# A change to a kernel

A Trainium2 kernel in raw Bass. Each change is traced through the code before it is run; then its result is given, and at the end why.

## The inputs

From the reference program:

~~~python
D_MODEL = 2048
BATCH = 1
SEQ = 256
DEPTH = 1
DEC_BATCH = 8
DEC_SEQ = 1
PAST_LEN = 2048
PAGE_SIZE = 128
N_MEM = 256
CHUNK = 128
GMLP_GROUPS = 6
GMLP_GROUP_DIM = 128
GMLP_WIDTH = GMLP_GROUPS * GMLP_GROUP_DIM
POOL_WINDOWS = (2, 4, 8, 16)
POOL_GROUPS = len(POOL_WINDOWS)
POOL_GROUP_DIM = 192
POOL_WIDTH = POOL_GROUPS * POOL_GROUP_DIM
POOL_STATE = max(POOL_WINDOWS) - 1
XA_HEADS = 4
XA_HEAD_DIM = 128
XA_WIDTH = XA_HEADS * XA_HEAD_DIM
N_BRANCHES = 3
IN_WIDTH = 2 * GMLP_WIDTH + POOL_WIDTH + XA_WIDTH + N_BRANCHES * D_MODEL
SPLITS = (GMLP_WIDTH, 2 * GMLP_WIDTH, 2 * GMLP_WIDTH + POOL_WIDTH,
          2 * GMLP_WIDTH + POOL_WIDTH + XA_WIDTH)
N_EXPERT_GROUPS = 4
EXPERTS_PER_GROUP = 8
N_EXPERTS = N_EXPERT_GROUPS * EXPERTS_PER_GROUP
TOP_K = 2
D_EXPERT = 512
EPS = 1e-6
kernel_name = "hybrid_gmlp_pool_memxattn_hmoe_step"
_drawn_inputs = setup_inputs
def setup_inputs(seed: int = 0) -> dict:
    key = jax.random.key(seed)
    ks = iter(jax.random.split(key, 48))
    f32 = jnp.float32
    def nrm(shape, scale):
        return jax.random.normal(next(ks), shape, f32) * scale
    def gain(shape):
        return 1.0 + 0.05 * jax.random.normal(next(ks), shape, f32)
    G, E = N_EXPERT_GROUPS, EXPERTS_PER_GROUP
    return {
        "x_prompt": nrm((BATCH, SEQ, D_MODEL), 1.0),
        "x_sample": nrm((DEC_BATCH, DEC_SEQ, D_MODEL), 1.0),
        "mem_prompt": nrm((BATCH, N_MEM, D_MODEL), 1.0),
        "cache_mem_k": nrm((DEPTH, DEC_BATCH, N_MEM, XA_HEADS, XA_HEAD_DIM), 1.0),
        "cache_mem_v": nrm((DEPTH, DEC_BATCH, N_MEM, XA_HEADS, XA_HEAD_DIM), 1.0),
        "state_pool": nrm((DEPTH, DEC_BATCH, POOL_STATE, POOL_WIDTH), 1.0),
        "g_mix": gain((DEPTH, D_MODEL)),
        "w_in": nrm((DEPTH, D_MODEL, IN_WIDTH), D_MODEL ** -0.5),
        "ln_v_g": gain((DEPTH, GMLP_WIDTH)),
        "ln_v_b": nrm((DEPTH, GMLP_WIDTH), 0.02),
        "w_s": nrm((DEPTH, GMLP_GROUPS, CHUNK, CHUNK), CHUNK ** -0.5),
        "b_s": gain((DEPTH, GMLP_GROUPS, CHUNK)),
        "w_pool": nrm((DEPTH, POOL_GROUPS, POOL_GROUP_DIM, POOL_GROUP_DIM), POOL_GROUP_DIM ** -0.5),
        "pool_scale": gain((DEPTH, POOL_WIDTH)),
        "g_mem": gain((DEPTH, D_MODEL)),
        "w_mkv": nrm((DEPTH, D_MODEL, 2 * XA_WIDTH), D_MODEL ** -0.5),
        "w_br_a": nrm((DEPTH, GMLP_WIDTH, D_MODEL), GMLP_WIDTH ** -0.5),
        "w_br_b": nrm((DEPTH, POOL_WIDTH, D_MODEL), POOL_WIDTH ** -0.5),
        "w_br_c": nrm((DEPTH, XA_WIDTH, D_MODEL), XA_WIDTH ** -0.5),
        "w_o": nrm((DEPTH, D_MODEL, D_MODEL), D_MODEL ** -0.5),
        "g_ffn": gain((DEPTH, D_MODEL)),
        "w_rg": nrm((DEPTH, D_MODEL, G), D_MODEL ** -0.5),
        "b_rg": nrm((DEPTH, G), 0.01),
        "w_re": nrm((DEPTH, G, D_MODEL, E), D_MODEL ** -0.5),
        "b_re": nrm((DEPTH, G, E), 0.01),
        "w_gate": nrm((DEPTH, G, E, D_MODEL, D_EXPERT), D_MODEL ** -0.5),
        "w_up": nrm((DEPTH, G, E, D_MODEL, D_EXPERT), D_MODEL ** -0.5),
        "w_down": nrm((DEPTH, G, E, D_EXPERT, D_MODEL), D_EXPERT ** -0.5),
        "g_final": gain((D_MODEL,)),
    }
def setup_inputs(seed=0):
    import zlib
    import numpy as np
    out = dict(_drawn_inputs(seed))
    spreads = {}
    factors = {'ln_v_b': 2.935, 'b_re': 8.39}
    for name, (base, spread) in spreads.items():
        noise = np.random.default_rng([zlib.crc32(name.encode()), seed]).standard_normal(out[name].shape)
        drawn = base * np.exp(spread * noise) if base else spread * noise
        out[name] = __import__('jax').numpy.asarray(drawn.astype(out[name].dtype))
    for name, factor in factors.items():
        out[name] = (out[name] * factor).astype(out[name].dtype)
    return out
~~~

## The kernel

This version passes the check below. Parts that the changes do not touch are left out, as marked.

~~~python
import concourse.bass as bass
from concourse import mybir
from contextlib import ExitStack
F32 = mybir.dt.float32
F32R = mybir.dt.float32r
I32 = mybir.dt.int32
ALU = mybir.AluOpType
ACT = mybir.ActivationFunctionType
AX = mybir.AxisListType
P = 128
D = 2048
KT = D // P
TP, TS = 256, 8
T = TP + TS
TILES = ((0, P), (P, P), (TP, TS))
# ... lines 16 to 18 left out
BW = GG * P
# ... lines 20 to 24 left out
NX = NG * NE
DE = 512
EPS = 1e-6
SCALE = float(DH) ** -0.5
CAP = 32
EPR = 4
ROUNDS = NX // EPR
CHUNK = 4096
CC = CHUNK // KT
# ... lines 34 to 38 left out
Z_COLS = (768, 1024, 1280, 2304, 2560, 1536, 1792, 2048, 0, 256, 512)
GATE_COL = 2816
# ... lines 41 to 51 stand in the diff
    _n += count
    return _n - count
# ... lines 54 to 72 left out
A_LT = _span(1)
A_POS = _span(1)
A_E = _n
AUX, TURN = 5, 4
# ... lines 77 to 83 stand in the diff
POOL_IN = ((0, 1), (0, 1, 2), (1, 2), (3, 4), (3, 4, 5), (4, 5))
N_PB = sum(len(ks) for ks in POOL_IN)
def branch_kernel(nc, io, outs):
    (x_prompt, x_sample, x_cols, mem_prompt, mem_cols, k_cols, cache_v, state_cols, gain_cols, dense_units, ln_v_g, ln_v_b,
     w_s_cols, b_s, pool_blocks, pool_scale, w_rg, b_rg, w_re, b_re, expert_chunks, g_final) = io
    (y_prompt, y_sample, new_k, new_v, new_st_p, new_st_s, new_gv) = outs
    ctx = ExitStack()
    with ctx:
        def sb(name, n, dt=F32):
            return ctx.enter_context(nc.sbuf_tensor(name, [P, n], dt))
        def sem(name):
            return ctx.enter_context(nc.semaphore(name))
        arena = -(-nc.sbuf_base // 32) * 32
        ring = sb("ring", 4 * CHUNK + P)
        x_all = sb("x_all", 3 * D)
        trunk = sb("trunk", 3 * KT * T)
        side = sb("side", 17424)
        ident = sb("ident", P)
        small = sb("small", 304)
        npass_i = sb("npass_i", 1, I32)
        bank = [ctx.enter_context(nc.psum_tensor(f"bank{i}", [P, 512], F32)) for i in range(8)]
        def view(t, at, *dims):
            n = 1
            for d in dims:
                n *= d
            v = t[:, at:at + n]
            if len(dims) == 1:
                return v
            names = "abc"[:len(dims)]
            pat = f"p ({' '.join(names)}) -> p {' '.join(names)}"
            return v.rearrange(pat, **dict(zip(names, dims)))
# ... lines 115 to 125 left out
        at = 0
        xs_rows, squares = view(side, 0, D), view(side, D, D)
# ... lines 128 to 132 left out
        gp = view(side, 2 * 3 * T, 4, T)
        hcol = view(side, 0, HRING, T)
# ... lines 135 to 141 stand in the diff
        diag = view(side, at + 1024, 5, P)
        Pp = [[view(side, at + b * 512 + t * NM, NM) for t in range(2)] for b in range(2)]
# ... lines 144 to 187 left out
        three = [mg_hi_f, mg_lo_f, split_part("xn_hi", TRUNK0, KT * T),
                 split_part("br_hi", SIDE0 + 4096, KT * T), split_part("br_lo", SIDE0 + 4096 + KT * T, KT * T),
                 split_part("xn_lo", CHUNK, KT * T)]
        mg_hi, mg_lo, xn_hi, br_hi, br_lo, xn_lo = [v.rearrange("p (j t) -> p j t", j=KT) for v in three]
        mem_hi = split_part("mem_hi", TRUNK0 + KT * T, KT * NM).rearrange("p (j t) -> p j t", j=KT)
        mem_lo = split_part("mem_lo", TRUNK0 + 2 * KT * T, KT * NM).rearrange("p (j t) -> p j t", j=KT)
# ... lines 194 to 205 stand in the diff
        at += 192
        far = view(side, at, 3, NX)
# ... lines 208 to 233 left out
        thr2 = view(side, at, 9)
# ... lines 235 to 241 stand in the diff
        at += 108
        pos = view(side, at, 3, NX + EPR)
# ... lines 244 to 246 left out
        assert at <= 4096 + 2 * KT * T
        at = 12544 + CHUNK
        wr = view(side, at, KT, 36)
# ... lines 250 to 262 stand in the diff
        gains, gmixc, gmemc, gffnr = view(small, 0, 48), view(small, 0, KT), view(small, 16, KT), view(small, 32, KT)
# ... lines 264 to 276 left out
        dg = view(small, 88, GG, TS)
        rc = view(small, 136, 4, 16)
# ... lines 279 to 285 stand in the diff
            sem("dg0_ready"), sem("xn_done"), sem("xn_hi_done"), sem("xn_ready"), sem("kt_ready"))
        gcol_in, const_in, ln_in, pool_in = sem("gcol_in"), sem("const_in"), sem("ln_in"), sem("pool_w_in")
        state_in, router_in, gfin_in = sem("state_in"), sem("router_in"), sem("gfin_in")
        cache_in = [sem(f"cache{i}_in") for i in range(6)]
        kv_out, gv_out, st_out, y_out = sem("kv_out"), sem("gv_out"), sem("st_out"), sem("y_out")
        z_ready, z_done = sem("z_ready"), sem("z_done")
        aux_ready, aux_done = sem("aux_ready"), sem("aux_done")
        br_ready, merged = sem("br_ready"), sem("merged")
        id_ok, pool_chain, rc_ok = sem("id_ok"), sem("pool_chain"), sem("rc_ok")
        act_chain, dve_chain = sem("act_chain"), sem("dve_chain")
        mem_sqrt, x_sqrt, ln_var, ln_sqrt = sem("mem_sqrt"), sem("x_sqrt"), sem("ln_var"), sem("ln_sqrt")
        ss_zero = sem("ss_zero")
        ln_done, negm_ready, exp_done = sem("ln_done"), sem("negm_ready"), sem("exp_done")
        ck_used, cv_used = sem("ck_used"), sem("cv_used")
        diff_ready, pad_ok = sem("diff_ready"), sem("pad_ok")
        s_ready, dg_ready = sem("s_ready"), sem("dg_ready")
        merge_step = sem("merge_step")
        sq_blk, h_var, h_sqrt, hsq_ready, rows_last, wr_ok, lt_ok, lgt_ready, hsq_done = (
            sem("sq_blk"), sem("h_var"), sem("h_sqrt"), sem("hsq_ready"), sem("rows_last"), sem("wr_ok"),
            sem("lt_ok"), sem("lgt_ready"), sem("hsq_done"))
        lg_ready, ht_ready, ht_done = sem("lg_ready"), sem("ht_ready"), sem("ht_done")
        pads_ok, qp_ready, u_used, ext_ready = sem("pads_ok"), sem("qp_ready"), sem("u_used"), sem("ext_ready")
        wsT_ok, zero_ok = sem("wsT_ok"), sem("zero_ok")
        raw_full = [sem("raw0_full"), sem("raw1_full")]
        hi_done, lo_done, br_split, br_hi_done = sem("hi_done"), sem("lo_done"), sem("br_split"), sem("br_hi_done")
        sp_step, xcol_in = sem("sp_step"), [sem("xcol0_in"), sem("xcol1_in")]
        lg_exp_in, lg_exp = sem("lg_exp_in"), sem("lg_exp")
        acc_ready, x_zero = sem("acc_ready"), sem("x_zero")
        tri_ok, sel_ready, np_ready = sem("tri_ok"), sem("sel_ready"), sem("np_ready")
# ... lines 315 to 321 stand in the diff
            return g * 64 + 16 * ((N_MKV + n) // 2 + 1)
# ... lines 323 to 329 stand in the diff
        def unit_load(sp, m, b):
# ... lines 331 to 333 left out
        def _(sp):
            def next_unit(m):
                if m >= 2:
                    sp.wait_ge(*lo_after(m - 2 - N_MKV))
                unit_load(sp, slice(m, m + 1), m % 2)
# ... lines 339 to 350 left out
            sp.dma_start(xs_rows[0:TS, :], x_sample[:, 0, :]).then_inc(x_in[1], 16)
# ... lines 352 to 359 left out
            for n in range(5 - N_MKV, N_Z + 2):
# ... lines 361 to 376 left out
                if n == 15:
                    values_load(2)
                    values_load(3)
                    sp.wait_ge(aux_ready, A_SS + 1)
# ... lines 381 to 386 left out
            with sp.Fori(0, N_GRP - 1) as g:
                for u in range(2, 10):
                    sp.wait_ge(*lo_after(N_Z + u - 2, g))
                    if u == 6:
                        sp.sem_inc(sp_step, 1)
# ... lines 392 to 405 stand in the diff
                    k = n - N_OUT
# ... lines 407 to 410 left out
                    if k >= 6 and k % 2 == 0:
# ... lines 412 to 417 stand in the diff
            sp.wait_ge(lg_ready, KT // 2 - 2)
            residual(KT - 2)
# ... lines 420 to 442 stand in the diff
                sp.wait_ge(y_final, i + 1)
                if i == 3:
                    sp.wait_ge(ya_final, 1)
                sp.dma_start(y_prompt[0, t * P:(t + 1) * P, cols], acc2[:, t, cols]).then_inc(y_out, 16)
            sp.wait_ge(y_final, 5)
            sp.wait_ge(ya_final, 2)
            sp.dma_start(y_sample[:, 0, :], acc(2, 0, D)).then_inc(y_out, 16)
            sp.wait_ge(y_out, 80)
        @block.gpsimd
        def _(pool):
            nc.gpsimd.memset(ident[:, :], 0.0).then_inc(pool_chain, 1)
            pool.wait_ge(pool_chain, 1)
# ... lines 455 to 460 stand in the diff
            row = lambda a, n: a.rearrange("(o n) -> o n", o=1).to_broadcast([n, a.shape[0]])
            pool.dma_start(wsT, w_s_cols).then_inc(const_in, 16)
            pool.dma_start(bs, b_s[0].rearrange("(o g) i -> o g i", o=1).to_broadcast([P, GG, P])).then_inc(const_in, 16)
            with nc.allow_non_contiguous_dma(reason="a few hundred words of per-channel constants"):
                pool.dma_start(pscale, pool_scale[0].rearrange("(k p) -> p k", p=P)).then_inc(const_in, 16)
                pool.dma_start(w00[0:TS, :], w_s_cols[0:1, :, 0].to_broadcast([TS, GG])).then_inc(const_in, 16)
# ... lines 467 to 483 left out
            pool.wait_ge(aux_ready, A_SO + 1)
            nc.gpsimd.memset(x[:, 2, :], 0.0).then_inc(x_zero, 1)
            pool.wait_ge(ln_done, 1)
            pool.dma_start(new_gv[0, :, 0, :], vN[0:TS, 2, :]).then_inc(gv_out, 16)
# ... lines 488 to 501 left out
            nc.gpsimd.tensor_tensor(wr, wr, gffnr.unsqueeze(2).to_broadcast([P, KT, 36]), ALU.mult).then_inc(wr_ok, 1)
            pool.wait_ge(br_ready, 2 * N_GRP)
# ... lines 504 to 509 stand in the diff
                           allow_small_or_imprecise_dtypes=True).then_inc(tri_ok, 1)
# ... lines 511 to 522 left out
            nc.gpsimd.memset(PwT, 0.0).then_inc(y_ready, 1)
# ... lines 524 to 527 left out
            pool.dma_start(x[S0:S0 + TS, 2, :], x[0:TS, 2, :]).then_inc(acc2_in, 16)
        @block.scalar
        def _(act):
            act.dma_start(gains, gain_cols).then_inc(gcol_in, 16)
            chain = [0]
            def link(ins):
                chain[0] += 1
                ins.then_inc(act_chain, 1)
                act.wait_ge(act_chain, chain[0])
# ... lines 537 to 539 left out
            def hi_piece(b, p):
                js = slice(p * KT // PIECES, (p + 1) * KT // PIECES)
                nc.scalar.activation(w_hi[b][:, js, :], raw[b][:, js, :], ACT.Copy).then_inc(hi_done, 1)
# ... lines 543 to 549 left out
            def mem_high(q):
                act.wait_ge(mem_in[q], 16)
                for j in range(4 * q, 4 * q + 4):
                    nc.scalar.activation(mem_hi[:, j, :], memT[:, j, :], ACT.Copy, scale=gmemc[:, j:j + 1]).then_inc(mem_hi_done, 1)
# ... lines 554 to 601 left out
            def exp_head(hd):
# ... lines 603 to 606 left out
                for t in range(2):
                    ins = nc.scalar.activation(Pp[hd % 2][t],
                                               ps[:, t * NM:(t + 1) * NM], ACT.Exp, bias=negm[:, hd, t:t + 1],
                                               scale=SCALE, accum_out=rs[:, hd, t:t + 1])
# ... lines 611 to 613 left out
            def exp_sample():
                act.wait_ge(negm_ready, 3)
                nc.scalar.activation(Ps, bank[2 + (A_SS + TURN) % AUX][:, 0:NM], ACT.Exp, bias=snegm,
                                     scale=SCALE, accum_out=srs).then_inc(exp_done, 1)
# ... lines 618 to 676 left out
            def branch_high(i):
                j0, j1 = BR_PARTS[i]
                nc.scalar.activation(br_hi[:, j0:j1, :], brT[:, j0:j1, :], ACT.Copy).then_inc(br_hi_done, 1)
# ... lines 680 to 699 left out
            nc.scalar.activation(lgT[64:64 + LG, :], bank[7][64:64 + LG, 0:T], ACT.Copy).then_inc(lgt_ready, 1)
            act.wait_ge(h_var, 1)
            nc.scalar.activation(rh, ssh, ACT.Sqrt, bias=eps_col).then_inc(h_sqrt, 1)
            act.wait_ge(aux_ready, A_O + KT)
            ps = bank[2 + (A_O + KT - 1 + TURN) % AUX]
            act.wait_ge(x_zero, 1)
            nc.scalar.activation(x[0:TS, 2, D - P:D], ps[0:TS, 2 * P:3 * P], ACT.Copy)
            nc.scalar.activation(x[:, 0:2, D - P:D], ps[:, 0:2 * P].rearrange("p (t c) -> p t c", t=2),
                                 ACT.Copy).then_inc(rows_last, 1)
# ... lines 709 to 713 left out
            for t in range(2):
                nc.scalar.activation(acc2[:, t, :], x[:, t, :], ACT.Copy).then_inc(acc_ready, 1)
            act.wait_ge(np_ready, 1)
            npass = act.value_load(npass_i[0:1, 0:1], min_val=1, max_val=9)
            with act.Fori(0, npass) as k:
                with act.Fori(0, ROUNDS) as r:
                    it = k * ROUNDS + r
                    act.wait_ge(e_used, it * CPR + (CREDIT + 8))
# ... lines 722 to 730 stand in the diff
                            if n == 3:
                                break
# ... lines 733 to 744 stand in the diff
                                     bias=ss_most[p0:p1, t:t + 1]).then_inc(f_sqrt, 1)
            act.wait_ge(f_rms, 2)
            nc.scalar.activation(acc2[:, 1, 1024:1536], acc2[:, 1, 1024:1536], ACT.Copy, scale=rx[:, 1:2]).then_inc(ya_final, 1)
            act.wait_ge(f_rms, 3)
            nc.scalar.activation(acc(2, 0, 1536), acc(2, 0, 1536), ACT.Copy, scale=rx[S0:S0 + TS, 2:3]).then_inc(ya_final, 1)
        @block.vector
        def _(dve):
            chain = [0]
            def link(ins):
                chain[0] += 1
                ins.then_inc(dve_chain, 1)
                dve.wait_ge(dve_chain, chain[0])
            def take(job):
                dve.wait_ge(aux_ready, job + 1)
# ... lines 759 to 763 left out
            V.memset(one_d, 1.0 / D).then_inc(pad_ok, 1)
            V.memset(eps_col, EPS).then_inc(ss_zero, 1)
            V.memset(small[:, 288:296], 1.0).then_inc(sq_done, 1)
            V.memset(rx, 1.0).then_inc(merged, 2)
            V.memset(rm, 1.0).then_inc(e_used, CREDIT)
# ... lines 769 to 779 left out
            def root_diag(root, i0, i1):
                link(V.reciprocal(r_all[:, i0:i1], r_all[:, i0:i1]))
                dve.wait_ge(id_ok, 1)
                for i in range(i0, i1):
                    V.tensor_scalar(diag[:, i, :], ident[:, :], r_all[:, i:i + 1], None, ALU.mult).then_inc(dg0_ready, 1)
# ... lines 785 to 1096 left out
            def slot_hot(e0, count):
                V.tensor_tensor(P01, pos[:, :, e0].unsqueeze(3).to_broadcast([P, 3, EPR, CAP]),
                                cidx.unsqueeze(1).unsqueeze(1).to_broadcast([P, 3, EPR, CAP]), ALU.is_equal).then_inc(p_step, 1)
                dve.wait_ge(p_step, count)
            def slot_weights(e0):
                V.tensor_tensor(Pw, P01, combx[:, :, e0].unsqueeze(3).to_broadcast([P, 3, EPR, CAP]), ALU.mult).then_inc(p_ready, 1)
# ... lines 1103 to 1110 left out
            def take_gather(q, base, job):
                dve.wait_ge(aux_ready, base + (A_E + job + 1))
                if q == 1:
                    V.tensor_copy(slot_rms, bank[7 - job % 2][:, 2 * P:2 * P + 1])
                V.tensor_tensor(xgT[:, 2 * q:2 * q + 2, :], bank[7 - job % 2][:, 0:2 * P].rearrange("p (j t) -> p j t", j=2),
                                gffnr[:, 2 * q:2 * q + 2].unsqueeze(2).to_broadcast([P, 2, P]), ALU.mult).then_inc(aux_done, 1)
# ... lines 1117 to 1126 left out
            for p1, t0, t1 in ((P, 0, 2), (TS, 2, 3)):
                n = t1 - t0
                hot = ohg[0:p1, t0:t1].unsqueeze(3).to_broadcast([p1, n, NG, NE])
                V.tensor_tensor(comb[0:p1, t0:t1], hot, esel[0:p1, t0:t1].unsqueeze(2).to_broadcast([p1, n, NG, NE]),
# ... lines 1131 to 1137 stand in the diff
            npass = dve.value_load(npass_i[0:1, 0:1], min_val=1, max_val=9)
            with dve.Fori(0, npass) as k:
                with dve.Fori(0, ROUNDS) as r:
                    it = k * ROUNDS + r
                    def add(n, job):
                        for t, (p0, p1, _, _) in enumerate(ACC):
                            dve.wait_ge(aux_ready, it * JPR + (A_E + job + t + 1))
                            xv = acc(t, n * 512, (n + 1) * 512)
                            V.tensor_tensor(xv, xv, bank[7 - (job + t) % 2][p0:p1, :], ALU.add).then_inc(aux_done, 1)
# ... lines 1147 to 1149 left out
                    dve.wait_ge(acc2_in, 16)
                    for t, (p0, p1, _, _) in enumerate(ACC):
                        dve.wait_ge(aux_ready, it * JPR + (A_E + JOB_LATE + t + 1))
                        V.tensor_copy(acc(t, 3 * 512, D), bank[2 + t][p0:p1, :]).then_inc(aux_done, 1)
                    dve.wait_ge(aux_ready, it * JPR + (A_E + JOB_PW + 1))
                    V.tensor_copy(PwT, bank[7 - JOB_PW % 2][:, 0:T]).then_inc(aux_done, 1)
                    slot_hot(bass.ds(r * EPR + EPR, EPR), k * (ROUNDS + 1) + (r + 2))
                    slot_weights(bass.ds(r * EPR + EPR, EPR))
                    dve.wait_ge(silu_done, it + 1)
                    dve.wait_ge(e_used, it * CPR + (CREDIT + 16))
                    V.scalar_tensor_tensor(out=h.rearrange("s j p -> s (j p)"), in0=bank[1][:, :], scalar=slot_rms, in1=hs,
                                           op0=ALU.mult, op1=ALU.mult).then_inc(h_ready, 1)
                    dve.wait_ge(aux_ready, it * JPR + (A_E + JOB_H + 1))
                    V.tensor_copy(hT.rearrange("p j s -> p (j s)"), bank[7 - JOB_H % 2][:, :]).then_inc(aux_done, 1)
                    take_gather(0, it * JPR, JOB_NEXT)
                    dve.wait_ge(sq_done, it * 9 + 1)
                    add(0, JOB_S[0])
                    add(1, JOB_S[1])
                    add(2, JOB_S[2])
                V.tensor_scalar(cidx, cidx, float(CAP), None, ALU.add).then_inc(p_step, 1)
                dve.wait_ge(p_step, k * (ROUNDS + 1) + (ROUNDS + 2))
# ... lines 1171 to 1179 stand in the diff
                V.reciprocal(rx[p0:p1, t:t + 1], rx[p0:p1, t:t + 1]).then_inc(f_rms, 1)
                dve.wait_ge(f_rms, t + 1)
            def scale(t, c0, c1):
                return V.tensor_scalar(acc(t, c0, c1), acc(t, c0, c1), rx[:, t:t + 1], None, ALU.mult)
# ... lines 1184 to 1190 stand in the diff
            scale_last(0).then_inc(y_final, 1)
            root(1)
            scale(1, 0, 1024).then_inc(y_final, 1)
# ... lines 1194 to 1197 left out
        def _(pe):
            mm, tr = nc.tensor.matmul, nc.tensor.transpose
# ... lines 1200 to 1219 left out
            def in_parts(signal, count):
                def rows(j):
                    if j % count == 0:
                        pe.wait_ge(signal, j // count + 1)
# ... lines 1224 to 1380 left out
            def out_rows(k):
# ... lines 1382 to 1385 left out
                ins.then_inc(aux_ready, 1)
# ... lines 1387 to 1392 left out
            def beside(k):
                def rows(j):
# ... lines 1395 to 1407 left out
            def stay_busy(n, b=1):
                for _ in range(n):
                    mm(bank[b][:, 0:P], ident[:, :], ident[:, :], start=True, stop=True)
# ... lines 1411 to 1414 left out
            for t in (2, 0, 1):
                t0, cnt = TILES[t]
# ... lines 1417 to 1419 left out
            ps = aux(A_LT)
            pe.wait_ge(lgt_ready, 2)
            pe.wait_ge(lt_ok, 2)
            for t, (t0, cnt) in enumerate(TILES):
                ins = mm(ps[0:cnt, t * LG:(t + 1) * LG], lgT[0:64 + LG, t0:t0 + cnt], fold[0:64 + LG, :], start=True, stop=True)
            ins.then_inc(aux_ready, 1)
            stay_busy(3)
            pe.wait_ge(rows_last, 1)
            for t in range(2):
# ... lines 1429 to 1435 stand in the diff
            mm(ps[:, 0:4 * NX], tri, sel4, start=True, stop=False)
            for u in range(3):
                ins = mm(ps[:, (u + 1) * NX:4 * NX].rearrange("p (t x) -> p t x", x=NX), ones,
                         self_[:, u, :].unsqueeze(1).to_broadcast([P, 3 - u, NX]), start=False, stop=u == 2)
            ins.then_inc(aux_ready, 1)
            stay_busy(4)
            def gather(q, base, job):
                pe.wait_ge(aux_done, base + (A_E + job - 1))
                ps = bank[7 - job % 2]
                for jj in range(2):
                    for t in range(3):
                        n = TILES[t][1]
                        ins = mm(ps[:, jj * P:(jj + 1) * P], hrow[0:n, t, 2 * q + jj, :], P01f[0:n, t, :],
                                 start=t == 0, stop=t == 2)
                if q == 1:
                    for t in range(3):
                        n = TILES[t][1]
                        ins = mm(ps[:, 2 * P:2 * P + 1], P01f[0:n, t, :], rh[0:n, t:t + 1], start=t == 0, stop=t == 2)
# ... lines 1454 to 1461 stand in the diff
            with pe.Fori(0, npass) as k:
                with pe.Fori(0, ROUNDS) as r:
                    it = k * ROUNDS + r
                    def eaux(q):
                        pe.wait_ge(aux_done, it * JPR + (A_E + q - 1))
                        return bank[7 - q % 2]
                    def scatter_late():
# ... lines 1469 to 1488 stand in the diff
                        if 1 <= c < 7:
                            gather(c + 1, it * JPR, c + 1)
                        if c == 7:
                            scatter_late()
                        if c == 8:
                            ps = eaux(JOB_PW)
                            pe.wait_ge(p_ready, it + 1)
                            for t, (t0, cnt) in enumerate(TILES):
                                ins = tr(ps[:, t0:t0 + cnt], Pwf[0:cnt, t, :], ident[0:cnt, 0:cnt])
                            ins.then_inc(aux_ready, 1)
                        if c == 0:
                            pe.wait_ge(aux_done, it * JPR + (A_E + JOB_NEXT + 1 - JPR))
                        elif c < 8:
                            pe.wait_ge(aux_done, it * JPR + (A_E + c + 1))
                        if c == 17:
                            pe.wait_ge(p_step, k * (ROUNDS + 1) + (r + 2))
                            gather(0, it * JPR, JOB_NEXT)
                        if c in (18, 20, 22):
                            scatter((c - 18) // 2)
# ... lines 1508 to 1515 stand in the diff
                            for j in range(4):
# ... lines 1517 to 1541 stand in the diff
_OUTS = [(1, 256, 2048), (8, 1, 2048), (128, 4, 256), (1, 1, 256, 4, 128), (128, 6, 15), (128, 768),
         (1, 8, 1, 768)]
def pack_experts(w_gate, w_up, w_down):
    import numpy as np
    out = np.empty((ROUNDS, CPR, P, CHUNK), np.float32)
    into = out.reshape(ROUNDS, CPR, P, 2, EPR, DE)
    for i, w in enumerate((w_gate, w_up)):
        w = np.asarray(w).reshape(ROUNDS, EPR, KT // 2, 2, P, DE)
# ... lines 1550 to 1557 left out
def pack_units(w_mkv, w_in, w_br_a, w_br_b, w_br_c, w_o):
# ... lines 1559 to 1566 left out
    for n in range(N_Z):
        c0 = Z_COLS[n // 2] + n % 2 * P
        put(N_MKV + n, win[:, c0:c0 + P])
    for g in range(N_GRP):
        for u in range(8):
            c0 = g * CC + u % 2 * P
# ... lines 1573 to 1586 left out
def pool_blocks(w_pool):
    import numpy as np
    full = np.zeros((BW, BW), np.float32)
# ... lines 1590 to 1598 left out
    arrays, ins, outs = {}, [], []
# ... lines 1600 to 1621 left out
~~~

## The check

Each version is built for the chip and then run in the instruction-level simulator with its race detector on. The run must end, and the outputs must be finite and agree with the reference within bounds. A version can fail by a data race, a semaphore race, a deadlock, NaN or inf, wrong values, a read of memory that it has not written, or a refusal by the build. The simulator fills memory that was never written with NaN and refuses most reads of bytes that still belong to an earlier tile.

## Change 1, to the kernel above

~~~diff
--- before.py
+++ after.py
@@ -41,11 +41,15 @@
 Z_V, Z_Q, Z_P, Z_U, Z_G = 8, 14, 18, 24, 30
 Z_O = Z_G + 6 * N_GRP
 Z_END = Z_O + 16
-ESLOTS = 8
 EORDER = (4, 5, 7, 6, 1, 0, 3, 2)
 EARLY = 5
 CPR = 24
-CREDIT = ESLOTS
+CREDIT = 8
+SLOT = [EORDER[c % 8] for c in range(CPR)]
+SLOT[14], SLOT[15], SLOT[22], SLOT[23] = 8, SLOT[6], SLOT[7], 8
+REFILL = ([(p, p + 8, 0) for p in range(6)] + [(6, 15, 0), (7, 22, 0)] + [(p, p + 8, 0) for p in range(8, 14)] +
+          [(14, 23, 0), (15, 6, 1)] + [(p, p - 16, 1) for p in range(16, 22)] + [(22, 7, 1), (23, 14, 1)])
+SP_STEPS = (0, 6, 7, 8, 14, 15, 16, 22, 23)
 _n = 0
 def _span(count):
     global _n
@@ -77,7 +81,7 @@
 JPR = 22
 BR_PARTS = ((12, 16), (0, 6), (6, 12))
 JOB_LATE, JOB_PW, JOB_H, JOB_NEXT, JOB_S = 8, 11, 12, 13, (14, 17, 20)
-S0 = 32
+S0, G0 = 32, 64
 ACC = ((0, P, 0, P), (0, P, P, P), (S0, S0 + TS, TP - S0, S0 + TS))
 HRING = 4
 LG = 36
@@ -135,7 +139,7 @@
         h_squares = view(side, 4 * T, T)
         lgT = view(side, 5 * T, T)
         fold = view(side, 6 * T, LG)
-        sq_rows = view(side, 7 * T, 3, P)
+        sq_rows = view(side, 6 * T + LG, 3, P)
         at = 4096
         vC = view(side, at, NH, NM)
         kvV = view(side, at + 1024, 2, 512)
@@ -194,12 +198,15 @@
         e_slot = {0: view(ring, 0, CHUNK), 1: view(ring, CHUNK, CHUNK), 2: view(ring, UNIT0 + CHUNK, CHUNK),
                   3: view(ring, UNIT0, CHUNK), 4: view(side, 4096, CHUNK), 5: view(side, 8192, CHUNK),
                   6: view(trunk, 0, CHUNK), 7: view(side, 12544, CHUNK)}
-        y = view(side, 0, 4, 512)
-        hs = view(side, 2048, 512)
-        h = view(side, 2560, 4, P)
+        nine_halves = [view(trunk, CHUNK + 2 * D, CHUNK // 2), view(side, 0, CHUNK // 2)]
+        def weights(s, jj):
+            half = nine_halves[jj] if s == 8 else e_slot[s][:, jj * (CHUNK // 2):(jj + 1) * (CHUNK // 2)]
+            return half.rearrange("p (e n) -> p e n", e=EPR)
+        y = view(side, 2048, 2, 512)
+        hs, h = view(side, 2048, 512), view(side, 2048, 4, P)
         hT = view(side, 3072, 4, P)
-        PwT = view(side, 3584, T)
-        at = 7 * T
+        PwT = view(side, 3784, T)
+        at = 2048
         beats = view(side, at, 192).rearrange("p (t i j) -> p t i j", t=3, i=NE)
         at += 192
         duel = view(side, at, 192).rearrange("p (t i j) -> p t i j", t=3, i=NE)
@@ -235,7 +242,7 @@
         at += 9
         npf = view(side, at, 2)
         at += 2
-        assert at <= 3584, at
+        assert at <= 3784, at
         at = 12288
         combx = view(side, at, 3, NX + EPR)
         comb = combx[:, :, 0:NX].rearrange("p t (g e) -> p t g e", g=NG)
@@ -250,13 +257,18 @@
         lgb = view(side, at + 576, 36)
         Pw = side[:, at:at + 384].rearrange("p (t e c) -> p t e c", t=3, e=EPR)
         Pwf = view(side, at, 3, P)
-        at += 384
+        at += 616
+        shift = view(side, at, S0 + TS)
+        at += S0 + TS
+        spread_g = view(side, at, P)
+        at += P
         assert at <= 17424, at
         acc2 = view(trunk, CHUNK, 2, D)
-        gfin = view(trunk, CHUNK + 2 * D, D)
         xgT = view(trunk, CHUNK + 3 * D, KT, P)
         P01 = trunk[:, CHUNK + 3 * D + KT * P:].rearrange("p (t e c) -> p t e c", t=3, e=EPR)
         P01f = view(trunk, CHUNK + 3 * D + KT * P, 3, P)
+        g_row = x_all[G0:G0 + 1, 2 * D:3 * D]
+        g_last = view(trunk, CHUNK + 3 * D + 4 * P, 512)
         hrow = x_all.rearrange("p (t j c) -> p t j c", t=3, j=KT)
         def acc(t, c0, c1):
             return acc2[:, t, c0:c1] if t < 2 else x[S0:S0 + TS, 2, c0:c1]
@@ -279,7 +291,7 @@
         wsum = view(small, 200, TS)
         tmp16 = view(small, 208, 16)
         smx, snegm, srs = view(small, 224, 1), view(small, 225, 1), view(small, 226, 1)
-        full = [sem(f"slot{i}_full") for i in range(8)]
+        full = [sem(f"slot{i}_full") for i in range(9)]
         mem_in, x_in, xt_in = [sem(f"mem{i}_in") for i in range(4)], [sem("x0_in"), sem("x1_in")], sem("xt_in")
         unit0_in, mrow_in, mem_hi_done, mem_ready, ones_ok = sem("unit0_in"), sem("mrow_in"), sem("mem_hi_done"), sem("mem_ready"), sem("ones_ok")
         dg0_ready, xn_done, xn_hi_done, xn_ready, kt_ready = (
@@ -315,7 +327,8 @@
         e_used, p_ready, p_step, silu_done, h_ready, y_ready = (
             sem("e_used"), sem("p_ready"), sem("p_step"), sem("silu_done"), sem("h_ready"), sem("y_ready"))
         sq_done, f_var, f_sqrt, f_rms = sem("sq_done"), sem("f_var"), sem("f_sqrt"), sem("f_rms")
-        half_full, acc2_in = sem("half_full"), sem("acc2_in")
+        half_full, acc2_in, shift_ok, spread_ok = sem("half_full"), sem("acc2_in"), sem("shift_ok"), sem("spread_ok")
+        gf_ready, gf2_ready, gf3_ready = sem("gf_ready"), sem("gf2_ready"), sem("gf3_ready")
         y_final, ya_final, fin_ready, fin_sq, y_zero = (
             sem("y_final"), sem("ya_final"), sem("fin_ready"), sem("fin_sq"), sem("y_zero"))
         def raw_count(n, g=0):
@@ -323,7 +336,9 @@
         def lo_after(n, g=0):
             return lo_done, g * (8 * PIECES) + PIECES * (N_MKV + n + 1)
         def expert_full(c):
-            return sum(16 for k in range(c % ESLOTS, c + 1, ESLOTS))
+            return sum(32 if k == 14 else 16 for k in range(c + 1) if SLOT[k] == SLOT[c])
+        def slot_fills(c):
+            return expert_full(max(k for k in range(CPR) if SLOT[k] == SLOT[c]))
         units_v = dense_units.rearrange("m p n -> p m n")
         chunk_v = expert_chunks.rearrange("r c p n -> p c r n")
         raw = [view(ring, b * KT * P, KT, P) for b in range(2)]
@@ -392,14 +407,17 @@
                     unit_load(sp, bass.ds(g * 8 + (N_MKV + N_Z + u), 1), u % 2)
             def residual(k):
                 sp.dma_start(hcol[:, k % HRING:k % HRING + 2, :], x_cols[:, k:k + 2, :]).then_inc(xcol_in[k // 2 % 2], 16)
+            def half_load(c, jj, round_of):
+                sp.dma_start(nine_halves[jj].rearrange("p (o n) -> p o n", o=1),
+                             chunk_v[:, c, round_of, jj * (CHUNK // 2):(jj + 1) * (CHUNK // 2)]).then_inc(
+                                 half_full if c == CPR - 1 and jj else full[8], 16)
             def expert_load(c, round_of):
-                s = EORDER[c % ESLOTS]
-                if c < CPR - 1:
+                s = SLOT[c]
+                if s == 8:
+                    half_load(c, 0, round_of)
+                    half_load(c, 1, round_of)
+                else:
                     sp.dma_start(e_slot[s].rearrange("p (o n) -> p o n", o=1), chunk_v[:, c, round_of, :]).then_inc(full[s], 16)
-                else:
-                    for part, signal in ((slice(0, CHUNK // 2), full[s]), (slice(CHUNK // 2, CHUNK), half_full)):
-                        sp.dma_start(e_slot[s][:, part].rearrange("p (o n) -> p o n", o=1),
-                                     chunk_v[:, c, round_of, part]).then_inc(signal, 16)
             for n in range(N_OUT - 6, N_OUT + 16):
                 next_unit(N_MKV + n)
                 if n >= N_OUT:
@@ -412,6 +430,9 @@
                         sp.wait_ge(aux_ready, A_O + k - 4)
                         sp.wait_ge(lg_ready, k // 2 - 2)
                         residual(k - 2)
+                    if k == 2:
+                        sp.wait_ge(x_zero, 1)
+                        sp.dma_start(g_row, g_final.rearrange("(o n) -> o n", o=1)).then_inc(gfin_in, 16)
                     if 3 <= k < 3 + 2 * EARLY and k % 2:
                         expert_load(k // 2 - 1, slice(0, 1))
             sp.wait_ge(aux_ready, A_O + KT - 4)
@@ -420,23 +441,27 @@
             for c, (signal, count) in enumerate((lo_after(N_OUT + 15), (z_ready, Z_END - 1), (z_ready, Z_END))):
                 sp.wait_ge(signal, count)
                 expert_load(EARLY + c, slice(0, 1))
-            sp.dma_start(gfin, g_final.rearrange("(o n) -> o n", o=1).to_broadcast([P, D])).then_inc(gfin_in, 16)
+            half_load(14, 0, slice(0, 1))
+            sp.wait_ge(aux_ready, A_LT + 1)
+            half_load(14, 1, slice(0, 1))
             sp.wait_ge(np_ready, 1)
             npass = sp.value_load(npass_i[0:1, 0:1], min_val=1, max_val=9)
             with sp.Fori(0, npass) as k:
                 with sp.Fori(2, ROUNDS + 1) as r:
-                    for c in range(ESLOTS, CPR + ESLOTS):
-                        sp.wait_ge(e_used, k * (ROUNDS * CPR) + r * CPR + (c + 1 - 2 * CPR))
-                        if c in (8, 16):
+                    for p, c, later in REFILL:
+                        sp.wait_ge(e_used, k * (ROUNDS * CPR) + r * CPR + (p + 1 + CREDIT - 2 * CPR))
+                        if p in SP_STEPS:
                             sp.sem_inc(sp_step, 1)
-                        expert_load(c % CPR, bass.ds(r + (c // CPR - 2), 1))
-                for c in range(ESLOTS, CPR):
-                    sp.wait_ge(e_used, k * (ROUNDS * CPR) + ((ROUNDS - 1) * CPR + c + 1))
-                    expert_load(c, slice(ROUNDS - 1, ROUNDS))
+                        expert_load(c, bass.ds(r + (later - 2), 1))
+                for p, c, later in REFILL:
+                    if not later:
+                        sp.wait_ge(e_used, k * (ROUNDS * CPR) + ((ROUNDS - 1) * CPR + p + 1 + CREDIT))
+                        expert_load(c, slice(ROUNDS - 1, ROUNDS))
                 with sp.If(k < npass - 1):
-                    for c in range(ESLOTS):
-                        sp.wait_ge(e_used, k * (ROUNDS * CPR) + (ROUNDS * CPR + c + 1))
-                        expert_load(c, slice(0, 1))
+                    for p, c, later in REFILL:
+                        if later:
+                            sp.wait_ge(e_used, k * (ROUNDS * CPR) + ((ROUNDS - 1) * CPR + p + 1 + CREDIT))
+                            expert_load(c, slice(0, 1))
                 sp.nop()
             for i in range(4):
                 t, cols = i // 2, slice(i % 2 * 1024, (i % 2 + 1) * 1024)
@@ -455,6 +480,10 @@
             nc.gpsimd.affine_select(out=ident[:, :], in_=ident[:, :], compare_op=ALU.not_equal, fill=1.0, base=0,
                                     pattern=[[-1, P]], channel_multiplier=1).then_inc(id_ok, 1)
             nc.gpsimd.memset(ones_0, 1.0).then_inc(ones_ok, 1)
+            nc.gpsimd.memset(spread_g, 0.0).then_inc(spread_ok, 1)
+            pool.wait_ge(spread_ok, 1)
+            nc.gpsimd.memset(spread_g[G0:G0 + 1, :], 1.0).then_inc(spread_ok, 1)
+            pool.wait_ge(spread_ok, 2)
             pool.wait_ge(z_ready, N_MKV)
             nc.gpsimd.memset(ppad_flat, 0.0).then_inc(zero_ok, 1)
             nc.gpsimd.memset(qpad_flat, 0.0).then_inc(zero_ok, 1)
@@ -504,6 +533,8 @@
             pool.wait_ge(merged, 2 + 2 * N_GRP)
             nc.gpsimd.memset(lgT, 0.0).then_inc(lt_ok, 1)
             nc.gpsimd.tensor_tensor(fold, ident[:, 0:LG], ident[:, 64:64 + LG], ALU.add).then_inc(lt_ok, 1)
+            nc.gpsimd.memset(shift[0:TS, 0:S0], 0.0).then_inc(shift_ok, 1)
+            nc.gpsimd.tensor_copy(shift[0:TS, S0:S0 + TS], ident[0:TS, 0:TS]).then_inc(shift_ok, 1)
             nc.gpsimd.memset(comb, 0.0).then_inc(tri_ok, 1)
             nc.gpsimd.memset(sel4, 0.0).then_inc(tri_ok, 1)
             nc.gpsimd.iota(cut2, pattern=[[1, NE]], base=2 - (NE - 1), channel_multiplier=0,
@@ -722,9 +753,9 @@
                     nc.scalar.activation(hs, bank[0][:, :], ACT.Silu, scale=slot_rms).then_inc(silu_done, 1)
                     for n in range(4):
                         act.wait_ge(e_used, it * CPR + (CREDIT + 18 + 2 * n))
-                        if n == 3:
-                            act.wait_ge(sq_done, it * 9 + 10)
-                        nc.scalar.activation(y[:, n, :], bank[2 + n][:, :], ACT.Copy).then_inc(y_ready, 1)
+                        if n:
+                            act.wait_ge(sq_done, it * 9 + (3 * n + 1))
+                        nc.scalar.activation(y[:, n % 2, :], bank[2 + n][:, :], ACT.Copy).then_inc(y_ready, 1)
                         if n == 0:
                             nc.scalar.activation(ssf[:, 2:3], eps_col, ACT.Sqrt)
                         for t, (p0, p1, _, _) in enumerate(ACC):
@@ -733,12 +764,12 @@
                             q = 3 * n + t
                             act.wait_ge(aux_done, it * JPR + (A_E + JOB_S[n] + t + 1))
                             act.wait_ge(sq_done, it * 9 + (q + 1))
-                            nc.scalar.activation(y[p0:p1, 3, :], acc(t, n * 512, (n + 1) * 512), ACT.Square,
+                            nc.scalar.activation(y[p0:p1, 1 - n % 2, :], acc(t, n * 512, (n + 1) * 512), ACT.Square,
                                                  scale=D ** -0.5, accum_out=ssh4[p0:p1, t, n:n + 1]).then_inc(sq_done, 1)
             act.wait_ge(f_var, 1)
             for t, (p0, p1, _, _) in enumerate(ACC):
                 act.wait_ge(fin_ready, t + 1)
-                nc.scalar.activation(y[p0:p1, t, :], bank[2 + t][p0:p1, :], ACT.Square, scale=D ** -0.5,
+                nc.scalar.activation(y[p0:p1, 0, :], bank[2 + t][p0:p1, :], ACT.Square, scale=D ** -0.5,
                                      accum_out=ssf[p0:p1, t:t + 1]).then_inc(fin_sq, 1)
                 act.wait_ge(fin_sq, t + 1)
                 nc.scalar.activation(rx[p0:p1, t:t + 1], ssf[p0:p1, t:t + 1], ACT.Sqrt,
@@ -1131,7 +1162,7 @@
                                 ALU.mult).then_inc(sel_ready, 1)
             dve.wait_ge(sel_ready, 4)
             slot_weights(slice(0, EPR))
-            V.memset(y[:, 3, :], 0.0).then_inc(y_zero, 1)
+            V.memset(y[:, 1, :], 0.0).then_inc(y_zero, 1)
             link(V.tensor_scalar(pos[:, :, NX:NX + EPR], pos[:, :, 0:EPR], -float(CAP), None, ALU.add))
             link(V.tensor_copy(combx[:, :, NX:NX + EPR], combx[:, :, 0:EPR]))
             dve.wait_ge(np_ready, 1)
@@ -1171,9 +1202,13 @@
             dve.wait_ge(sq_done, npass * (9 * ROUNDS) + 1)
             link(V.tensor_reduce(ss_most, ssh4[:, :, 0:3], AX.X, ALU.add))
             V.tensor_scalar(ss_most, ss_most, EPS, None, ALU.add).then_inc(f_var, 1)
-            dve.wait_ge(gfin_in, 16)
-            for t, (p0, p1, _, _) in enumerate(ACC):
-                link(V.tensor_tensor(acc(t, 0, 1536), acc(t, 0, 1536), gfin[p0:p1, 0:1536], ALU.mult))
+            for q, signal in ((0, gf_ready), (1, gf_ready), (6, gf2_ready)):
+                dve.wait_ge(signal, npass * ROUNDS)
+                c0 = 512 * min(q, 2)
+                for t, (p0, p1, _, _) in enumerate(ACC):
+                    ins = V.tensor_tensor(acc(t, c0, c0 + 512), acc(t, c0, c0 + 512), bank[q][p0:p1, :], ALU.mult)
+            dve.wait_ge(gf3_ready, npass * ROUNDS)
+            link(V.tensor_copy(g_last, bank[7][:, :]))
             def root(t):
                 p0, p1, _, _ = ACC[t]
                 dve.wait_ge(f_sqrt, t + 1)
@@ -1184,7 +1219,7 @@
             def scale_last(t):
                 p0, p1, _, _ = ACC[t]
                 return V.scalar_tensor_tensor(out=acc(t, 1536, D), in0=bank[2 + t][p0:p1, :], scalar=rx[p0:p1, t:t + 1],
-                                              in1=gfin[p0:p1, 1536:D], op0=ALU.mult, op1=ALU.mult)
+                                              in1=g_last[p0:p1, :], op0=ALU.mult, op1=ALU.mult)
             root(0)
             scale(0, 0, 1024).then_inc(y_final, 1)
             scale(0, 1024, 1536)
@@ -1429,7 +1464,9 @@
                 if t == 0:
                     pe.wait_ge(aux_done, A_O + KT - 1)
                 mm(bank[2 + t][:, :], ident[:, :], x[:, t, 3 * 512:D], start=True, stop=False)
-            stay_busy(5)
+            pe.wait_ge(shift_ok, 2)
+            mm(bank[4][0:S0 + TS, :], shift[0:TS, :], x[0:TS, 2, 3 * 512:D], start=True, stop=False)
+            stay_busy(3)
             pe.wait_ge(sel_ready, 2)
             pe.wait_ge(tri_ok, 9)
             ps = aux(A_POS)
@@ -1454,8 +1491,8 @@
                 ins.then_inc(aux_ready, 1)
             pe.wait_ge(p_step, 1)
             gather(0, 0, 0)
-            pe.wait_ge(acc2_in, 16)
-            mm(bank[4][0:S0 + TS, :], ident[:, 0:S0 + TS], x[:, 2, 3 * 512:D], start=True, stop=False)
+            pe.wait_ge(spread_ok, 2)
+            pe.wait_ge(gfin_in, 16)
             pe.wait_ge(np_ready, 1)
             npass = pe.value_load(npass_i[0:1, 0:1], min_val=1, max_val=9)
             pe.wait_ge(aux_done, A_E + 1)
@@ -1469,20 +1506,21 @@
                         pe.wait_ge(y_ready, it * 4 + 1)
                         pe.wait_ge(y_zero, 1)
                         for t, (_, _, t0, cnt) in enumerate(ACC):
-                            mm(bank[2 + t][0:cnt, :], PwT[:, t0:t0 + cnt], y[:, 3, :], start=False,
+                            mm(bank[2 + t][0:cnt, :], PwT[:, t0:t0 + cnt], y[:, 1, :], start=False,
                                stop=True).then_inc(aux_ready, 1)
                     def last_columns(t):
                         cnt = ACC[t][3]
                         rows = acc2[:, t, 3 * 512:D] if t < 2 else x[:, 2, 3 * 512:D]
                         mm(bank[2 + t][0:cnt, :], ident[:, 0:cnt], rows, start=True, stop=False)
+                    def final_gain(q, b):
+                        return mm(bank[b][:, :], spread_g, x[:, 2, q * 512:(q + 1) * 512], start=True, stop=True)
                     def scatter(n):
                         for t, (_, _, t0, cnt) in enumerate(ACC):
                             ps = eaux(JOB_S[n] + t)
                             if t == 0:
                                 pe.wait_ge(y_ready, it * 4 + (n + 2))
-                            mm(ps[0:cnt, :], PwT[:, t0:t0 + cnt], y[:, n, :], start=True, stop=True).then_inc(aux_ready, 1)
+                            mm(ps[0:cnt, :], PwT[:, t0:t0 + cnt], y[:, n % 2, :], start=True, stop=True).then_inc(aux_ready, 1)
                     for c in range(CPR):
-                        s = EORDER[c % ESLOTS]
                         if c == 1:
                             pe.wait_ge(aux_done, it * JPR + (A_E + 1))
                             gather(1, it * JPR, 1)
@@ -1508,8 +1546,15 @@
                         if c == 19:
                             pe.wait_ge(aux_done, it * JPR + (A_E + JOB_LATE + 3))
                             last_columns(0)
+                        if c == 17:
+                            final_gain(0, 0)
                         if c == 21:
                             last_columns(1)
+                        if c == 19:
+                            final_gain(1, 1).then_inc(gf_ready, 1)
+                        if c == CPR - 1:
+                            pe.wait_ge(aux_done, it * JPR + (A_E + JOB_S[2] + 3))
+                            final_gain(2, 6).then_inc(gf2_ready, 1)
                         if c == 16:
                             ps = eaux(JOB_H)
                             pe.wait_ge(h_ready, it + 1)
@@ -1517,25 +1562,26 @@
                                 ins = tr(ps[:, j * P:(j + 1) * P], h[:, j, :], ident[:, :])
                             ins.then_inc(aux_ready, 1)
                             pe.wait_ge(aux_done, it * JPR + (A_E + JOB_H + 1))
-                        pe.wait_ge(full[s], it * expert_full(CPR - ESLOTS + c % ESLOTS) + expert_full(c))
-                        w = e_slot[s].rearrange("p (j e n) -> p j e n", e=EPR, j=2)
+                        pe.wait_ge(full[SLOT[c]], it * slot_fills(c) + expert_full(c))
                         for jj in range(2):
+                            w = weights(SLOT[c], jj)
                             if jj and c == CPR - 1:
                                 last_columns(2)
+                                final_gain(3, 7).then_inc(gf3_ready, 1)
                                 pe.wait_ge(half_full, it * 16 + 16)
                             for e in range(EPR):
                                 sl = slice(e * CAP, (e + 1) * CAP)
                                 if c < 16:
                                     j = 2 * (c % 8) + jj
-                                    ins = mm(bank[c // 8][sl, :], xgT[:, j, sl], w[:, jj, e, :], start=j == 0, stop=j == KT - 1)
+                                    ins = mm(bank[c // 8][sl, :], xgT[:, j, sl], w[:, e, :], start=j == 0, stop=j == KT - 1)
                                 else:
                                     n, j = (c - 16) // 2, 2 * (c % 2) + jj
-                                    ins = mm(bank[2 + n][sl, :], hT[:, j, sl], w[:, jj, e, :],
+                                    ins = mm(bank[2 + n][sl, :], hT[:, j, sl], w[:, e, :],
                                              start=j == 0, stop=j == 3)
                         ins.then_inc(e_used, 1)
             pe.wait_ge(y_ready, npass * (4 * ROUNDS) + 1)
             for t, (_, _, t0, cnt) in enumerate(ACC):
-                mm(bank[2 + t][0:cnt, :], PwT[:, t0:t0 + cnt], y[:, 3, :], start=False, stop=True).then_inc(fin_ready, 1)
+                mm(bank[2 + t][0:cnt, :], PwT[:, t0:t0 + cnt], y[:, 1, :], start=False, stop=True).then_inc(fin_ready, 1)
 _INS = ["x_prompt", "x_sample", "x_cols", "mem_prompt", "mem_cols", "k_cols", "cache_mem_v", "state_cols", "gain_cols",
         "dense_units", "ln_v_g", "ln_v_b", "w_s_cols", "b_s", "pool_blocks", "pool_scale", "w_rg", "b_rg", "w_re", "b_re",
         "expert_chunks", "g_final"]
~~~

### Trace

1. Hunks in order.
- Constants: `ESLOTS` goes; `SLOT`, `REFILL`, `SP_STEPS` arrive. `G0 = 64`.
- Views: `sq_rows` to side 1620; a ninth slot in `nine_halves`; `y` shrinks to two blocks at side 2048 with `hs` and `h` on its first block; `PwT` to 3784; scratch to 2048; `shift`, `spread_g`, `g_row` and `g_last` are new; `gfin` goes.
- Semaphores: `full` has nine, plus `shift_ok`, `spread_ok`, `gf_ready`, `gf2_ready`, `gf3_ready`.
- SP: `half_load`, gain row load, refill loops.
- Pool: memsets of `spread_g` and `shift`.
- ACT: `y` indices alternate. DVE: final gains come from banks 0, 1, 6, 7.
- PE: early bank 4 matmul, `final_gain`, new slot counts.

2. Slot table. `EORDER` gives chunks 0..7 slots 4,5,7,6,1,0,3,2. The right side of the tuple assignment is evaluated first, so 14→8, 15→3, 22→2, 23→8. Users: slot 3 has 6, 15; slot 2 has 7, 22; slot 8 has 14, 23; every other slot has three chunks eight apart. Each `REFILL` pair keeps its slot: (6,15), (7,22), (14,23), (15,6), (22,7), (23,14), (16,0). All 24 chunks appear once as a target.

3. Do the refill waits name the right use? `e_used` starts at 8. Chunk p of round i brings it to 8+24i+p+1. At r=2 the wait is p+9, which is round 0. At r=ROUNDS it is round ROUNDS-2, and the load index is r-2 or r-1. The tail covers the last round; entries with `later` run only for another pass and load round 0. Waits rise throughout.

4. Do the full counts agree? Slot 8: chunk 14 posts 32, chunk 23 posts 16 on `full[8]` and 16 on `half_full`. `expert_full(14)`=32, `expert_full(23)`=48, `slot_fills`=48. In round 1 chunk 14 waits for 80. Slot 3: 16, 32, fills 32. The two halves of chunk 14 share a semaphore, and the Trainium skill's DMA page warns that increments of DMAs in flight mix; the only wait is for their full sum, and chunk 23 is issued only after 14 was used. No partial count is relied on.

5. Ninth slot bytes. Half 0 is trunk 8192..10240, exactly the old `gfin`, loaded at the same place. Half 1 is side 0..2048. It covers `hcol` (0..1056), `h_squares` (to 1320), `lgT` (to 1584), `fold` (to 1620), `sq_rows` (to 2004). SP first waits `aux_ready, A_LT + 1`, after the matmul that reads `lgT` and `fold`. Are the last `sq_rows` accesses earlier too? Those lines are left out. Scratch begins at 2048 and clears the slot; its end is at most 3784, where `PwT` starts, ending at 4048, below slot 4 at 4096.

6. The two-block `y`. `hs` and `h` are the same 512 words; the DVE product is elementwise in place. PE transposes `h` at c=16; ACT writes `y[:,0]` after c=17 is used. n=0 squares go to `y[:,1]`, whose late scatter was at c=7. n=1 waits `sq_done` it*9+4, after those three squares. Its squares go to `y[:,0]` after `aux_done` of scatter 1, which follows scatter 0 on PE. n=2 waits +7 and squares into block 1 after scatter 2, past scatter 1. n=3 waits +10 and leaves block 1 for `scatter_late`, which now reads `y[:, 1, :]`. In the next round `hs` overwrites block 0, last read at c=22.

7. Does the added ACT wait close a cycle? n=1 needs scatter 0 added by DVE; PE issues scatter 0 at c=18, needing only y n=0. Scatter 1 at c=20 then waits for n=1. DVE's add 0 needs nothing from n=1. No cycle.

8. Gain row. Pool zeroes x[:,2,:]; SP waits `x_zero` and writes partition 64. Sample rows use 0..8 and 32..40. `last_columns(2)` contracts with `ident[:, 0:40]`, whose row 64 is zero, so the gain adds nothing. `spread_g` has ones in partition 64 only, so `final_gain` gives the row on all partitions; other rows are finite. PE waits `spread_ok` 2 and `gfin_in` 16. Whether a left-out instruction reads all 128 partitions of x[:,2,:] beside that DMA is not visible.

9. `final_gain` reads rows 32..40, which DVE updates. q=0 at c=17 precedes scatter 0 at c=18. q=1 at c=19 precedes scatter 1 at c=20. q=2 waits `A_E + 23`, all adds done. q=3 reads columns copied before the c=19 wait. The removed `acc2_in` wait: DVE waits for it before the `JOB_LATE` copies, and PE's `eaux(JOB_H)` needs `aux_done` A_E+11, so the copy has landed before c=17.

10. Banks. Bank 0 was read by Silu and bank 1 by the `h` product; both precede `h_ready`, waited for at c=16. Banks 6 and 7 are written at c=23 once all 22 jobs are taken. Round starts overwrite them with start=True; the last round leaves them. DVE waits `npass * ROUNDS` on each signal; q=6 maps to column 1024. Each multiply has one PSUM input, and tile 2 uses partitions 32..40 on both. `g_last` at trunk 10752..11264 lies in `xgT` blocks 4..7, idle by then.

11. Early bank 4 matmul. `shift[i,32+i]`=1 moves rows 0..8 to 32..40; `shift_ok` 2 covers both writes, and x is covered by `rows_last` and `aux_done`. Is bank 4 idle? `A_LT` and `A_POS` also take banks from 2..6, and their numbers come from left-out spans. If either were bank 4, its data or this partial sum would be lost. The printed lines do not fix the residue; the existing early use of banks 2 and 3 shows that A_POS avoids those.

12. Space in side: 16640+616=17256, past `lgb` at 17252; `shift` to 17296, `spread_g` to 17424, the exact size. `spread_g` is written at kernel start, and any early occupants of 17296..17424 would be in left-out lines. `shift` is written after the merge.

13. The final squares use `y[p0:p1, 0, :]` serially with `fin_sq` waits while PE reads block 1. The `y[:,1]` memset at side 2560..3072 follows selection and `slot_weights` on DVE itself.

14. Forecast: every chain on the printed lines closes. The riskiest new access is `final_gain` over all partitions of x[:,2,:], closed by its placement at c=17 and c=19 and by `pe.wait_ge(aux_done, it * JPR + (A_E + JOB_S[2] + 3))`. What remains is unseen: the last `sq_rows` accesses, bank 4's earlier job, the early life of `spread_g`, readers beside the gain DMA. Any of these would most likely show as a race. A pass is the likelier outcome.

Verdict before the run: it passes the check (chance of passing: 70 in 100).

### Result

The version passed the check. It also gave the right result on a Trainium2 chip.

## Why change 1 passed

A near version failed with a data race:

~~~text
PsumBankConflict: PSUM bank conflict (core 0): PE WRITE(bank6) and the earlier PE WRITE(bank6) both use PSUM bank 6, partitions 0-31, and nothing orders them: the earlier instruction is PE instruction #5828 and engine PE is only synchronized with PE instructions through #5819. PSUM collision: two Tensor Engine matmuls from different row tiles (stationary operands at SBUF partitions 64 and 0, tiling mode 32x128) write the same PSUM bank quadrant (partitions 0-127 and 0-127) without ordering. The PE array runs different row tiles of one tiling mode concurrently; on trn2 this is NRT error 1004 (PSUM_COLLISION) at 4 or more fp32 columns per matmul and silently wrong sums at 1-2 columns.
[cut]
~~~

From that version to this one (the hunks that bear on the fault; 4 others are left out):

~~~diff
--- before.py
+++ after.py
@@ -268,5 +268,5 @@
         P01 = trunk[:, CHUNK + 3 * D + KT * P:].rearrange("p (t e c) -> p t e c", t=3, e=EPR)
         P01f = view(trunk, CHUNK + 3 * D + KT * P, 3, P)
-        g_row, ones_row = x_all[G0:G0 + 1, 2 * D:3 * D], ones_g[G0:G0 + 1, :]
+        g_row = x_all[G0:G0 + 1, 2 * D:3 * D]
         g_last = view(trunk, CHUNK + 3 * D + 4 * P, 512)
         hrow = x_all.rearrange("p (t j c) -> p t j c", t=3, j=KT)
@@ -481,5 +481,8 @@
                                     pattern=[[-1, P]], channel_multiplier=1).then_inc(id_ok, 1)
             nc.gpsimd.memset(ones_0, 1.0).then_inc(ones_ok, 1)
-            nc.gpsimd.memset(ones_g, 1.0).then_inc(ones_g_ok, 1)
+            nc.gpsimd.memset(spread_g, 0.0).then_inc(spread_ok, 1)
+            pool.wait_ge(spread_ok, 1)
+            nc.gpsimd.memset(spread_g[G0:G0 + 1, :], 1.0).then_inc(spread_ok, 1)
+            pool.wait_ge(spread_ok, 2)
             pool.wait_ge(z_ready, N_MKV)
             nc.gpsimd.memset(ppad_flat, 0.0).then_inc(zero_ok, 1)
@@ -1508,8 +1511,8 @@
                     def last_columns(t):
                         cnt = ACC[t][3]
-                        rows, n = (acc2[:, t, 3 * 512:D], P) if t < 2 else (x[0:S0 + TS, 2, 3 * 512:D], S0 + TS)
-                        mm(bank[2 + t][0:cnt, :], ident[0:n, 0:cnt], rows, start=True, stop=False)
+                        rows = acc2[:, t, 3 * 512:D] if t < 2 else x[:, 2, 3 * 512:D]
+                        mm(bank[2 + t][0:cnt, :], ident[:, 0:cnt], rows, start=True, stop=False)
                     def final_gain(q, b):
-                        return mm(bank[b][:, :], ones_row, g_row[:, q * 512:(q + 1) * 512], start=True, stop=True)
+                        return mm(bank[b][:, :], spread_g, x[:, 2, q * 512:(q + 1) * 512], start=True, stop=True)
                     def scatter(n):
                         for t, (_, _, t0, cnt) in enumerate(ACC):
@@ -1544,12 +1547,12 @@
                             pe.wait_ge(aux_done, it * JPR + (A_E + JOB_LATE + 3))
                             last_columns(0)
+                        if c == 17:
+                            final_gain(0, 0)
                         if c == 21:
                             last_columns(1)
-                        if c == 18:
-                            final_gain(0, 0)
-                        if c == 20:
+                        if c == 19:
                             final_gain(1, 1).then_inc(gf_ready, 1)
                         if c == CPR - 1:
-                            pe.wait_ge(aux_done, it * JPR + (A_E + JOB_S[2] + 2))
+                            pe.wait_ge(aux_done, it * JPR + (A_E + JOB_S[2] + 3))
                             final_gain(2, 6).then_inc(gf2_ready, 1)
                         if c == 16:
~~~

The riskiest new access is a gain matmul sharing a PSUM bank with matmuls whose stationary operand has few rows. `gather(1, ...)` writes bank 6 at c=1 of each round, and its third piece has 8 rows at partition 0. In the near version `final_gain(2, 6)` used `ones_row`, one row at partition 64. Both are then 32-row tiles of one tiling mode, in different row tiles. The message reports exactly that: stationary operands at partitions 64 and 0, mode 32x128, bank 6, unordered. It does not name lines. The pair is likely `final_gain(2, 6)` of one round and the `gather(1, ...)` of the next, which no PE wait separates: the `aux_done` counts do not cover the gain matmul.

The deciding rule is in the message and the Trainium skill's PSUM page: different row tiles of one tiling mode may not write one PSUM bank quadrant together, and the hardware does not order them.

Here `mm(bank[b][:, :], spread_g, x[:, 2, q * 512:(q + 1) * 512], start=True, stop=True)` contracts all 128 partitions, so it is no row tile at 64. `spread_g` is zero except row `G0`, so the result is still the gain row. Reading every row now touches the sample sums; q=0 at c=17 and q=1 at c=19 come before their scatters, and q=2 waits `A_E + JOB_S[2] + 3`.

The trace in hindsight. The forecast was right. Steps 8 to 10 carried it: zero rows in `spread_g`, the order against the adds, and banks free when written. The main hazard was not raised, though: step 10 says that round starts overwrite the gain banks, without asking which PE row tiles the two writes use. Its answer is the full-height operand that step 8 describes for another purpose. The passing run leaves no simulator fault from the doubts of steps 5, 8, 11 and 12, all of which rested on left-out lines: the last `sq_rows` access, other readers of the x tile, the earlier job in bank 4, and the early life of side 17296..17424.

To carry over. When a matmul with a short stationary operand starting off partition 0 is added, compare its row tile, tiling mode and bank with the short matmuls before and after it on that bank, and look between them for a PE wait that covers the earlier one. If it is widened to all partitions instead, recheck who writes the extra rows.
